# A change to a kernel

A Trainium2 kernel in raw Bass. Each change is traced through the code before it is run; then its result is given, and at the end why.

## The inputs

From the reference program:

~~~python
D_MODEL = 1024
BATCH = 1
SEQ = 128
DEPTH = 2
DEC_BATCH = 1
DEC_SEQ = 512
PAST_LEN = 128
GRID_W = 64
POS_BASE = 10000.0
EPS = 1e-6
A_HEADS = 4
A_DK = 128
A_DV = 128
A_DIM = A_HEADS * A_DV
SHORT_CONV = 7
CHUNK = 64
B_CH = D_MODEL // 2
B_CONV = 31
MIX_WIDTH = A_DIM + B_CH
P_AB = 4 * A_DIM + 4 * A_HEADS + 2 * B_CH
C_GROUPS = 8
PEER_HEADS = 8
PEER_KEYS = 128
PEER_N = PEER_KEYS * PEER_KEYS
PEER_DK = 128
PEER_TOPK = 16
PEER_BLOCK = 128
kernel_name = 'hybrid_deltanet_conformer_fnet_peer_diffusion_step'
F32 = jnp.float32
_drawn_inputs = setup_inputs
def setup_inputs(seed: int = 0) -> dict:
    key = jax.random.key(seed)
    ks = jax.random.split(key, 32)
    ne = (DEPTH + 1) // 2
    no = DEPTH // 2
    nrm = lambda i, shape, scale: jax.random.normal(ks[i], shape, F32) * scale
    dt = jnp.exp(jax.random.uniform(ks[12], (ne, 2, A_HEADS), F32, math.log(1e-3), math.log(0.1)))
    return {
        'x_prompt': nrm(0, (BATCH, SEQ, D_MODEL), 1.0),
        'x_sample': nrm(1, (DEC_BATCH, DEC_SEQ, D_MODEL), 1.0),
        'state_delta': nrm(2, (DEC_BATCH, ne, 2, A_HEADS, A_DK, A_DV), 0.1),
        'c': nrm(3, (DEC_BATCH, D_MODEL), 1.0),
        'c_ctx': nrm(4, (D_MODEL,), 1.0),
        'ada_w': nrm(5, (DEPTH, D_MODEL, 6 * D_MODEL), 0.5 * D_MODEL ** -0.5),
        'ada_b': nrm(6, (DEPTH, 6 * D_MODEL), 0.02),
        'norm1_g': 1.0 + nrm(7, (DEPTH, D_MODEL), 0.02),
        'norm2_g': 1.0 + nrm(8, (DEPTH, D_MODEL), 0.02),
        'w_in_ab': nrm(9, (ne, D_MODEL, P_AB), D_MODEL ** -0.5),
        'conv_qkv_w': nrm(10, (ne, SHORT_CONV, 3 * A_DIM), SHORT_CONV ** -0.5),
        'a_log': jnp.log(jax.random.uniform(ks[11], (ne, 2, A_HEADS), F32, 1.0, 16.0)),
        'dt_bias': dt + jnp.log(-jnp.expm1(-dt)),
        'delta_norm_g': 1.0 + nrm(13, (ne, A_DV), 0.02),
        'conf_dw_w': nrm(14, (ne, B_CONV, B_CH), B_CONV ** -0.5),
        'conf_dw_b': nrm(15, (ne, B_CH), 0.02),
        'conf_ln_g': 1.0 + nrm(16, (ne, B_CH), 0.02),
        'conf_ln_b': nrm(17, (ne, B_CH), 0.02),
        'w_out_ab': nrm(18, (ne, MIX_WIDTH, D_MODEL), MIX_WIDTH ** -0.5),
        'w_out_c': nrm(19, (no, D_MODEL, D_MODEL), D_MODEL ** -0.5),
        'peer_wq': nrm(20, (DEPTH, D_MODEL, PEER_HEADS * 2 * PEER_DK), D_MODEL ** -0.5),
        'peer_k1': nrm(21, (DEPTH, PEER_HEADS, PEER_KEYS, PEER_DK), PEER_DK ** -0.5),
        'peer_k2': nrm(22, (DEPTH, PEER_HEADS, PEER_KEYS, PEER_DK), PEER_DK ** -0.5),
        'peer_u': nrm(23, (DEPTH, PEER_N, D_MODEL), D_MODEL ** -0.5),
        'peer_v': nrm(24, (DEPTH, PEER_N, D_MODEL), 0.5),
        'final_norm_g': 1.0 + nrm(25, (D_MODEL,), 0.02),
    }
def setup_inputs(seed=0):
    import zlib
    import numpy as np
    out = dict(_drawn_inputs(seed))
    spreads = {}
    factors = {'state_delta': 5.589,
     'norm2_g': 19.276,
     'delta_norm_g': 75.809,
     'conf_dw_b': 5.543,
     'conf_ln_g': 74.504,
     'conf_ln_b': 75.687,
     'final_norm_g': 23.697}
    for name, (base, spread) in spreads.items():
        noise = np.random.default_rng([zlib.crc32(name.encode()), seed]).standard_normal(out[name].shape)
        drawn = base * np.exp(spread * noise) if base else spread * noise
        out[name] = jnp.asarray(drawn.astype(out[name].dtype))
    for name, factor in factors.items():
        out[name] = (out[name] * factor).astype(out[name].dtype)
    return out
~~~

## The kernel

This version passes the check below. Parts that the changes do not touch are left out, as marked.

~~~python
from contextlib import ExitStack
import numpy as np
import concourse.bass as bass
from concourse import mybir
F32 = mybir.dt.float32
F32R = mybir.dt.float32r
U32 = mybir.dt.uint32
ALU = mybir.AluOpType
ACT = mybir.ActivationFunctionType
AX = mybir.AxisListType
P = 128
D = 1024
NC = D // P
S_CTX, S_DEC = 128, 512
T = S_CTX + S_DEC
TILES = T // P
SEGS = ((0, S_CTX), (S_CTX, T))
HALF = T // 2
# ... lines 19 to 21 left out
HEADS = 4
# ... lines 23 to 27 left out
LEN_A = T + 3 * PAD_A
LEN_B = T + 3 * PAD_B
B_CH = D // 2
PEER_HEADS = 8
TOPK = 16
NSC = 2 * PEER_HEADS
# ... lines 34 to 37 left out
class Sems:
    def __init__(self, nc, stage):
        self.nc, self.stage, self.taken = nc, stage, []
    def __call__(self, name):
        self.taken.append(self.nc.alloc_semaphore(f"{self.stage}_{name}"))
# ... lines 43 to 46 left out
class Steps:
    def __init__(self, eng, sem):
        self.eng, self.sem, self.n = eng, sem, 0
    def done(self, ins):
        ins.then_inc(self.sem, 1)
        self.n += 1
        return self.n
    def wait(self, n=None):
        self.eng.wait_ge(self.sem, self.n if n is None else n)
    def link(self, ins):
        self.done(ins)
        self.wait()
class LoopSteps(Steps):
# ... lines 60 to 62 left out
    def wait(self, n=None):
        self.eng.wait_ge(self.sem, self.t * self.per + (self.n if n is None else n))
# ... lines 65 to 69 left out
def load_stage(nc, m, d):
    sm = Sems(nc, "load")
    loaded, added = sm("loaded"), sm("added")
    with nc.sbuf_tensor("pos", [P, NC, S_DEC], F32) as pos:
# ... lines 74 to 88 left out
SLAB = 512
SLABS = 6 * D // SLAB
WINDOW = 2 * (2 * SLABS - 1)
class Modulation:
    def __init__(self, nc, sm, es, m, d, l, first, count):
        self.nc, self.m, self.d, self.l, self.first, self.count = nc, m, d, l, first, count
        self.full, self.used = ([sm(f"slab_{x}{j}") for j in range(2)] for x in ("full", "used"))
        self.rows_ready, self.turned, self.steps = sm("rows_ready"), sm("mod_turned"), sm("mod_steps")
        self.slab = es.enter_context(nc.sbuf_tensor(f"slab{l}{first}", [P, 2, NC, SLAB], F32))
        self.rows = es.enter_context(nc.sbuf_tensor(f"modrows{l}{first}", [P, SLAB], F32))
# ... lines 99 to 123 left out
    def finish(self, dve):
        m, l, b = self.m, self.l, SLAB // P
        st = Steps(dve, self.steps)
        dve.wait_ge(self.turned, 1)
        cols = slice(b * self.first, b * (self.first + self.count))
        st.link(self.nc.vector.tensor_tensor(
            m["mod"][:, l].rearrange("p a c k -> p (a c) k")[:, cols].rearrange("p (n b) k -> p b n k", b=b),
            self.mod_ps[:].rearrange("p b (n k) -> p b n k", k=2),
            m["adab"][:, l, cols].rearrange("p (n b) -> p b n", b=b).unsqueeze(3).to_broadcast([P, b, self.count, 2]), ALU.add))
        parts = range(self.first * SLAB // D, (self.first + self.count) * SLAB // D)
        for n in range(2):
            if 1 + 3 * n in parts:
                st.link(self.nc.vector.scalar_tensor_tensor(
                    out=m["amul"][:, l, n], in0=m["mod"][:, l, 1 + 3 * n], scalar=1.0,
                    in1=m["gains"][:, 2 * l + n, :].unsqueeze(2).to_broadcast([P, NC, 2]), op0=ALU.add, op1=ALU.mult))
def ada_stage(nc, m, d):
    sm = Sems(nc, "ada")
# ... lines 141 to 169 left out
        for (a, b), ps in zip(SEGS, psums):
            mm = nc.tensor.matmul(ps[:, 0:b - a], ones[:], sq[:, c % 2, a:b], start=c == 0, stop=c == n - 1)
        mm.then_inc(sq_used, 1)
def norm_stage(nc, m, tag, mul, add, out):
    sm = Sems(nc, tag)
    sq_ready, sq_used, var_ready, std_ready, steps = (sm(x) for x in ("sq_ready", "sq_used", "var_ready", "std_ready", "steps"))
# ... lines 176 to 178 left out
    with nc.sbuf_tensor(tag + "sq", [P, 2, T], F32) as sq, nc.sbuf_tensor(tag + "var", [P, T], F32) as var, \
            nc.sbuf_tensor(tag + "rstd", [P, T], F32) as rstd, nc.sbuf_tensor(tag + "xn", [P, 2, T], F32) as xn, \
            nc.sbuf_tensor(tag + "h", [P, 2, T], F32) as h, \
            nc.psum_tensor(tag + "ssA", [P, 128], F32) as ssA, nc.psum_tensor(tag + "ssB", [P, 512], F32) as ssB:
# ... lines 183 to 242 left out
def block_products(nc, ps, j, whi, wlo, hi, lo, beside=()):
# ... lines 244 to 254 left out
def project_stage(nc, tag, w_dram, nb, hi, lo, on_act, evacuate, store=None, beside=None):
    sm = Sems(nc, tag)
    raw_full, hi_done, split, mm_done, evac_done = (
        [sm(f"{x}{j}") for j in range(2)] for x in ("raw_full", "hi_done", "split", "mm_done", "evac_done"))
    stored = [sm(f"stored{j}") for j in range(2)] if store is not None else None
    n_it = nb // 2
    other = beside(sm) if beside else None
    with nc.sbuf_tensor(tag + "raw", [P, 2, NC * P], F32) as raw, nc.sbuf_tensor(tag + "whi", [P, 2, NC * P], F32R) as whi, \
            nc.sbuf_tensor(tag + "wlo", [P, 2, NC * P], F32R) as wlo, \
            nc.psum_tensor(tag + "ps0", [P, 2, 512], F32) as ps0, nc.psum_tensor(tag + "ps1", [P, 2, 512], F32) as ps1:
        psums = (ps0, ps1)
        def take(eng, i, j):
            eng.wait_ge(mm_done[j], i + 2)
            if store is not None:
                eng.wait_ge(stored[j], (i + 1) * 16)
            eng.nop(nofuse=True)
            evacuate(i * 2 + j, j, psums[j]).then_inc(evac_done[j], 1)
            if store is not None:
                hold(eng, evac_done[j], i + 2)
                buf, dram = store
                eng.dma_start(dram[bass.ds(i * 2 + j, 1)].rearrange("o p n -> p (o n)"), buf[:, j]).then_inc(stored[j], 16)
        with nc.Block() as block:
            @block.sync
            def _(sp):
                credit(sp, split + mm_done + evac_done)
                if store is not None:
                    credit(sp, stored, 16)
                if other:
                    other.load(sp)
                with sp.Fori(0, n_it) as i:
                    for j in range(2):
                        hold(sp, split[j], i + 1)
                        sp.dma_start(raw[:, j], w_dram[bass.ds(i * 2 + j, 1)].rearrange("o p n -> p (o n)")).then_inc(raw_full[j], 16)
            @block.scalar
            def _(act):
                def split_hi(i, j):
                    act.wait_ge(raw_full[j], (i + 1) * 16)
                    act.wait_ge(mm_done[j], i + 1)
                    nc.scalar.copy(whi[:, j, :], raw[:, j, :]).then_inc(hi_done[j], 1)
                if on_act:
                    run_ahead(act, n_it, split_hi, lambda i, j: take(act, i, j))
                    for x in stored or ():
                        act.wait_ge(x, 16 * (n_it + 1))
                else:
                    with act.Fori(0, n_it) as i:
                        for j in range(2):
                            split_hi(i, j)
            @block.vector
            def _(dve):
                def split_lo(i, j):
                    dve.wait_ge(hi_done[j], i + 1)
                    nc.vector.tensor_tensor(wlo[:, j, :], raw[:, j, :], whi[:, j, :].bitcast(F32), ALU.subtract).then_inc(split[j], 1)
                if on_act:
                    if other:
                        other.start(dve)
                    with dve.Fori(0, n_it) as i:
                        for j in range(2):
                            split_lo(i, j)
                            if other:
                                other.step(dve, i, j)
                    if other:
                        other.finish(dve, n_it)
                else:
                    run_ahead(dve, n_it, split_lo, lambda i, j: take(dve, i, j))
            @block.tensor
            def _(pe):
                with pe.Fori(0, n_it) as i:
                    for j in range(2):
                        pe.wait_ge(split[j], i + 2)
                        pe.wait_ge(evac_done[j], i + 1)
                        block_products(nc, psums[j], j, whi, wlo, hi, lo).then_inc(mm_done[j], 1)
    sm.close()
def copy_out(nc, dst, first=0):
    def evacuate(n, j, ps):
        return nc.scalar.copy(halves(dst[:, bass.ds(n + first, 1), :].rearrange("p o t -> p (o t)")), ps[:, :, 0:HALF])
    return evacuate
def add_to_x(nc, m, gate):
    def evacuate(n, j, ps):
        for half, a, b, k in PIECES:
            x = m["xT"][:, bass.ds(n, 1), a:b].rearrange("p o t -> p (o t)")
            g = gate[:, bass.ds(n, 1), k:k + 1].rearrange("p o t -> p (o t)")
            last = nc.vector.scalar_tensor_tensor(out=x, in0=ps[:, half, a - half * HALF:b - half * HALF], scalar=g, in1=x,
                                                  op0=ALU.mult, op1=ALU.add)
        return last
# ... lines 339 to 367 stand in the diff
        qt = shelf[:, 0:NSC * P].rearrange("p (n t) -> p n t", t=P)
        sc = shelf[:, NSC * P:2 * NSC * P]
        hrow = shelf[:, 2 * NSC * P:2 * NSC * P + D]
# ... lines 371 to 523 stand in the diff
            for n in range(PAIRS):
                if n >= RING:
                    pool.wait_ge(dot_done, n - RING + 1)
                nc.gpsimd.indirect_dma_start(out=ring[:, n % RING, :], out_offset=None, in_=table,
                                             in_offset=bass.IndirectOffsetOnAxis(ap=eidx[:, n:n + 1], axis=0)).then_inc(row_full[n % RING], 16)
        @block.vector
        def _(dve):
            v = nc.vector
# ... lines 532 to 548 stand in the diff
                    st.done(v.max(out_v[:, h, 0:8], values))
                st.wait()
                for values, _, h in pairs:
                    st.done(v.max_index(out_i[:, h, 0:8], out_v[:, h, 0:8], values))
                for values, scratch, h in pairs:
                    st.done(v.match_replace(scratch, out_v[:, h, 0:8], values, NEG))
                st.wait()
                for _, scratch, h in pairs:
                    st.done(v.max(out_v[:, h, 8:16], scratch))
# ... lines 558 to 620 stand in the diff
                    dve.wait_ge(row_full[n % RING], 16 * (n // RING + 1))
                    v.tensor_tensor_reduce(ring[:, n % RING, :], ring[:, n % RING, :], hrow, 1.0, 0.0, ALU.mult, ALU.add,
                                           ew[:, n:n + 1]).then_inc(dot_done, 1)
            dve.wait_ge(gelu_done, 1)
            v.tensor_tensor(ew[:], ew[:], eg[:], ALU.mult).then_inc(weighed, 1)
            dve.wait_ge(weighed, 1)
    sm.close()
def experts_out_stage(nc, m, tag, v_dram, g_dram, a_dram, x_dram, gate, eidx, ew):
    sm = Sems(nc, tag)
    v_full, ga_full, row_full = ([sm(f"{x}{j}") for j in range(3)] for x in ("v_full", "ga_full", "row_full"))
    x_full, v_hi, v_lo, w_ready, w_hi, w_lo, mm_done, chunk_done, added, axpy, turned, joined = (
        sm(x) for x in ("x_full", "v_hi", "v_lo", "w_ready", "w_hi", "w_lo", "mm_done", "chunk_done", "added", "axpy", "turned",
                        "joined"))
    with ExitStack() as es:
        sb = lambda n, shape, dt=F32: es.enter_context(nc.sbuf_tensor(tag + n, shape, dt))
        raw = sb("raw", [P, 3, D])
        vhi, vlo = sb("vhi", [P, 3, D], F32R), sb("vlo", [P, 3, D], F32R)
        ga = sb("ga", [P, 3, 2, S_DEC])
        w = sb("w", [P, 3, S_DEC])
        whi, wlo = sb("whi", [P, 3, S_DEC], F32R), sb("wlo", [P, 3, S_DEC], F32R)
        ring, acc = sb("ring", [P, 3, D]), sb("acc", [P, 2, D])
        psums = [es.enter_context(nc.psum_tensor(f"{tag}ps{c}", [P, S_DEC], F32)) for c in range(NC)]
        ident = m["mats"][:, IDENT, :]
        block = es.enter_context(nc.Block())
        @block.sync
        def _(sp):
            for s in range(P):
                if s >= 3:
                    sp.wait_ge(v_lo, s - 2)
                sp.dma_start(raw[:, s % 3], v_dram[s * P:(s + 1) * P, :]).then_inc(v_full[s % 3], 16)
                if s >= 3:
                    sp.wait_ge(w_ready, s - 2)
                for k, src in enumerate((g_dram, a_dram)):
                    sp.dma_start(ga[:, s % 3, k], src[s]).then_inc(ga_full[s % 3], 16)
                if s == 4:
                    sp.dma_start(m["xT"][:], x_dram).then_inc(x_full, 16)
        @block.scalar
        def _(act):
            for s in range(P):
                act.wait_ge(v_full[s % 3], 16 * (s // 3 + 1))
                if s >= 3:
                    act.wait_ge(mm_done, s - 2)
                nc.scalar.copy(vhi[:, s % 3, :], raw[:, s % 3, :]).then_inc(v_hi, 1)
                act.wait_ge(w_ready, s + 1)
                nc.scalar.copy(whi[:, s % 3, :], w[:, s % 3, :]).then_inc(w_hi, 1)
        @block.gpsimd
        def _(pool):
            def gather(n):
                if n >= 3:
                    pool.wait_ge(axpy, n - 2)
                nc.gpsimd.indirect_dma_start(out=ring[:, n % 3, :], out_offset=None, in_=v_dram,
                                             in_offset=bass.IndirectOffsetOnAxis(ap=eidx[:, n:n + 1], axis=0)).then_inc(row_full[n % 3], 16)
            for s in range(P):
                pool.wait_ge(v_hi, s + 1)
                nc.gpsimd.tensor_tensor(vlo[:, s % 3, :], raw[:, s % 3, :], vhi[:, s % 3, :].bitcast(F32), ALU.subtract).then_inc(v_lo, 1)
                gather(s)
        @block.vector
        def _(dve):
            v = nc.vector
            def product(s):
                dve.wait_ge(ga_full[s % 3], 32 * (s // 3 + 1))
                if s >= 3:
# ... lines 683 to 685 left out
            for s in range(P):
# ... lines 687 to 689 left out
                v.tensor_tensor(wlo[:, s % 3, :], w[:, s % 3, :], whi[:, s % 3, :].bitcast(F32), ALU.subtract).then_inc(w_lo, 1)
                if s >= 1:
                    n = s - 1
                    dve.wait_ge(row_full[n % 3], 16 * (n // 3 + 1))
                    if n < 2:
                        v.tensor_scalar(acc[:, n, :], ring[:, n % 3, :], ew[:, n:n + 1], None, ALU.mult).then_inc(axpy, 1)
                    else:
                        dve.wait_ge(axpy, n - 1)
                        v.scalar_tensor_tensor(out=acc[:, n % 2, :], in0=ring[:, n % 3, :], scalar=ew[:, n:n + 1], in1=acc[:, n % 2, :],
                                               op0=ALU.mult, op1=ALU.add).then_inc(axpy, 1)
            n = PAIRS - 1
            dve.wait_ge(row_full[n % 3], 16 * (n // 3 + 1))
            dve.wait_ge(axpy, n - 1)
            v.scalar_tensor_tensor(out=acc[:, n % 2, :], in0=ring[:, n % 3, :], scalar=ew[:, n:n + 1], in1=acc[:, n % 2, :],
                                   op0=ALU.mult, op1=ALU.add).then_inc(axpy, 1)
            dve.wait_ge(axpy, PAIRS)
            v.tensor_tensor(acc[:, 0, :], acc[:, 0, :], acc[:, 1, :], ALU.add).then_inc(joined, 1)
# ... lines 707 to 737 left out
IDENT, IOTA, INCL, NMATS = 0, 1, 2, 4
STRICT, LEVEL = 0, 2
NMASKS = LEVEL + 2 * LEVELS
def constants():
    r, c = np.arange(P)[:, None], np.arange(P)[None, :]
    mats = [r == c, np.broadcast_to(c, (P, P)), r <= c, r >= c, r < c, r > c]
    for level in range(LEVELS):
        s = 1 << level
        pair = r // (2 * s) == c // (2 * s)
# ... lines 747 to 752 left out
def decay_stage(nc, m, d, hi, lo, lg, beta, gcol):
    sm = Sems(nc, "decay")
    full, wsplit, rows_made, rows_taken, made, steps, act_steps, summed = (
        sm(x) for x in ("full", "wsplit", "rows_made", "rows_taken", "made", "steps", "act_steps", "summed"))
    K = 4 * HEADS
    with nc.sbuf_tensor("wab", [P, NC, 16], F32) as wab, nc.sbuf_tensor("wabhi", [P, NC, 16], F32R) as wabhi, \
            nc.sbuf_tensor("wablo", [P, NC, 16], F32R) as wablo, nc.sbuf_tensor("alog", [P, 2, 8], F32) as alog, \
            nc.sbuf_tensor("alpha", [P, TILES, 8], F32) as alpha, nc.sbuf_tensor("abuf", [P, 3, TILES, 8], F32) as abuf, \
            nc.sbuf_tensor("abrows", [P, T], F32) as rows, nc.psum_tensor("abT", [P, 2, 512], F32) as abT, \
            nc.psum_tensor("abps", [P, TILES, 16], F32) as abps, nc.psum_tensor("gps", [P, TILES, 8], F32) as gps:
# ... lines 763 to 816 left out
class ShortConvolution:
    def __init__(self, nc, sm, d, src, dst, w):
        self.nc, self.d, self.src, self.dst, self.w = nc, d, src, dst, w
# ... lines 820 to 827 left out
    def step(self, dve, i, j):
        v, n = self.nc.vector, LEN_A - TAPS_A + 1
        half = (TAPS_A + 1) // 2
        for tap in range(j * half, min((j + 1) * half, TAPS_A)):
            if tap:
                hold(dve, self.conv, i * (2 * TAPS_A) + 2 * tap)
            for e in range(2):
                b = bass.ds(i * 2 + e, 1)
                flat = lambda ap: ap.rearrange("p o t -> p (o t)")
# ... lines 837 to 839 left out
                else:
                    ins = v.scalar_tensor_tensor(out=out, in0=x, scalar=wt, in1=out, op0=ALU.mult, op1=ALU.add)
                ins.then_inc(self.conv, 1)
    def finish(self, dve, n_it):
        dve.wait_ge(self.conv, n_it * 2 * TAPS_A)
EARLY_TAPS = 3
def qkv_norm_stage(nc, m, d, dst, zc, z, hh, acc, w):
    conf = zc[:, HEADS:, :]
    N_B = B_CH // P
    sm = Sems(nc, "conv")
# ... lines 850 to 852 left out
        sm(x) for x in ("sq_ready", "sq_used", "var_ready", "std_ready", "inv_ready", "normed", "silued"))
    with nc.sbuf_tensor("csq", [P, 2, N], F32) as sq, \
            nc.sbuf_tensor("cvar", [P, 2, T], F32) as var, nc.sbuf_tensor("cstd", [P, 2, T], F32) as std, \
            nc.psum_tensor("cA", [P, 512], F32) as cA, nc.psum_tensor("cB", [P, 512], F32) as cB, \
            nc.psum_tensor("cC", [P, 512], F32) as cC, nc.psum_tensor("cD", [P, 512], F32) as cD, \
            ExitStack() as es:
        psums = ((cA, cB), (cC, cD))
# ... lines 860 to 924 left out
class ConformerConvolution:
# ... lines 926 to 928 left out
    def gate(self, dve, conf):
# ... lines 930 to 938 left out
    def taps(self, dve, taps):
        v, nb, n = self.nc.vector, B_CH // P, LEN_B - TAPS_B + 1
        for tap in taps:
            for b in range(nb):
# ... lines 943 to 947 left out
                else:
                    ins = v.scalar_tensor_tensor(out=out, in0=x, scalar=wt, in1=out, op0=ALU.mult, op1=ALU.add)
                ins.then_inc(self.sem, 1)
                self.n += 1
def conformer_stage(nc, m, d, out, hh, acc, w, hi, lo, first):
    sm = Sems(nc, "conf")
    NB = B_CH // P
    N = LEN_B - TAPS_B + 1
    taps_done, sq_ready, sq_used, steps, act_steps, sum_done, centred, var_done, scaled, split = (
        sm(x) for x in ("taps_done", "sq_ready", "sq_used", "steps", "act_steps", "sum_done", "centred",
                        "var_done", "scaled", "split"))
    with nc.sbuf_tensor("bsq", [P, 2, N], F32) as sq, \
            nc.sbuf_tensor("bmean", [P, N], F32) as mean, nc.sbuf_tensor("brstd", [P, N], F32) as rstd, \
            nc.psum_tensor("bA", [P, 512], F32) as bA, nc.psum_tensor("bB", [P, 512], F32) as bB, \
# ... lines 962 to 1039 left out
def tokens_stage(nc, m, qkv, tok):
    sm = Sems(nc, "tok")
    made, taken = ([sm(f"{x}{j}") for j in range(2)] for x in ("made", "taken"))
    with nc.psum_tensor("tA", [P, HEADS, P], F32) as tA, nc.psum_tensor("tB", [P, HEADS, P], F32) as tB:
# ... lines 1044 to 1062 left out
def delta_stage(nc, m, d, qkv, tok, lg, beta, gcol, o_acc, state_out):
    sm = Sems(nc, "delta")
# ... lines 1065 to 1070 left out
    with ExitStack() as es:
        sb = lambda n, shape, dt=F32: es.enter_context(nc.sbuf_tensor("dl_" + n, shape, dt))
        lgb, betab = sb("lgb", [P, DH, P]), sb("betab", [P, DH, P])
        egbc, dt_, nm, pt = sb("egbc", [P, DH, P]), sb("dt", [P, DH, P]), sb("nm", [P, DH, P]), sb("pt", [P, DH, P])
        X, Z, Qt = sb("X", [P, DH, P]), sb("Z", [P, DH, P]), sb("Qt", [P, DH, P])
# ... lines 1076 to 1078 left out
        gl, kd, eg, egl, beg = (sb(n, [P, DH]) for n in ("gl", "kd", "eg", "egl", "beg"))
# ... lines 1080 to 1082 left out
        ident = m["mats"][:, IDENT, :]
# ... lines 1084 to 1275 left out
def gated_norm_stage(nc, m, o_acc, z, hi, lo):
    sm = Sems(nc, "onorm")
    sq_ready, made, var_ready, std_ready, steps, out_ready, hi_ready, root_used = (
        sm(x) for x in ("sq_ready", "made", "var_ready", "std_ready", "steps", "out_ready", "hi_ready", "root_used"))
    with nc.sbuf_tensor("osq", [P, HEADS, T], F32) as sq, nc.sbuf_tensor("ovar", [P, HEADS, T], F32) as var, \
            nc.psum_tensor("oA", [P, 512], F32) as oA, nc.psum_tensor("oB", [P, 512], F32) as oB:
# ... lines 1282 to 1320 left out
    sm = Sems(nc, "dft")
    full, dhi, dlo, one_mm, one_hi, one_lo, two_mm, two_hi, two_lo, two_out = (
        sm(x) for x in ("full", "dhi", "dlo", "one_mm", "one_hi", "one_lo", "two_mm", "two_hi", "two_lo", "two_out"))
# ... lines 1324 to 1326 left out
        sb = lambda n, shape, dt=F32: es.enter_context(nc.sbuf_tensor("ft_" + n, shape, dt))
# ... lines 1328 to 1407 left out
        sb = lambda es, n, shape, dt=F32: es.enter_context(nc.sbuf_tensor(n, shape, dt))
# ... lines 1409 to 1418 left out
        g_dram = nc.dram_tensor("g_scratch", [P, P, S_DEC], F32, kind="Internal").ap()
        a_dram = nc.dram_tensor("a_scratch", [P, P, S_DEC], F32, kind="Internal").ap()
# ... lines 1421 to 1448 left out
        sb = lambda e, n, shape, dt=F32: e.enter_context(nc.sbuf_tensor(n, shape, dt))
# ... lines 1450 to 1483 left out
    with nc.sbuf_tensor(tag + "eidx", [P, P], U32) as eidx, nc.sbuf_tensor(tag + "ew", [P, P], F32) as ew, \
            nc.sbuf_tensor(tag + "eg", [P, P], F32) as eg:
# ... lines 1486 to 1521 left out
    keys = np.stack([g(peer_k1), g(peer_k2)], 2)
# ... lines 1523 to 1562 left out
~~~

## The check

Each version is built for the chip and then run in the instruction-level simulator with its race detector on. The run must end, and the outputs must be finite and agree with the reference within bounds. A version can fail by a data race, a semaphore race, a deadlock, NaN or inf, wrong values, a read of memory that it has not written, or a refusal by the build. The simulator fills memory that was never written with NaN and refuses most reads of bytes that still belong to an earlier tile. The race detector takes semaphore waits and drains, with what follows from them, as order. Queue order serves between TensorE's matmuls and transposes, except in the row-tile case below; on another engine it does not order a compute instruction's write after an earlier compute instruction's read, whatever the distance. It also counts as data races, when nothing orders them, two engines on one PSUM bank and 32-partition quadrant, reads included; two matmuls from different row tiles of one tiling mode into one bank and quadrant; and two Pool instructions in which different Q7 cores both read or both write the same 16 partitions, the cores being counted from each operand's start partition. A wait on an engine's compute instruction covers its earlier compute instructions. Most reads of SBUF or PSUM bytes last written under another tensor's name are refused, padding included.

## Change 1, to the kernel above

~~~diff
--- before.py
+++ after.py
@@ -339,29 +339,52 @@
     return evacuate
 QUAD = 4
 NQ = P // QUAD
+DEC_TILES = S_DEC // P
+NQUADS = NQ * DEC_TILES
+HALF_QUADS = NQ // 2
+HALF_TOK = P // 2
 STORES = 4
-DEC_TILES = S_DEC // P
-PRE = 16
-PER = (P - PRE) // DEC_TILES
-ROUTE = [1] + [PRE + PER * k for k in range(DEC_TILES)]
-FIRST_QUADS = 13
-QUADS = 3
+WIN = 23
+W0 = 32
+SCORES = [1, 15] + [W0 + WIN * k for k in range(DEC_TILES - 1)]
+WINDOWS = [W0 + WIN * k for k in range(DEC_TILES)]
 PAIRS = P
 RING = 3
+def quad_plan():
+    plan = [[] for _ in range(P)]
+    for k, w in enumerate(WINDOWS):
+        for q in range(NQ):
+            plan[w + q * WIN // NQ].append(k * NQ + q)
+    return plan
+def route_plan(n_tasks):
+    plan = [[] for _ in range(P)]
+    for k, s in enumerate(SCORES):
+        span = (12, 11)[k] if k < 2 else WIN - 6
+        for i in range(n_tasks):
+            plan[s + 2 + i * span // n_tasks].append((k, i))
+    return plan
+def dot_plan():
+    plan, n = [[] for _ in range(P)], 0
+    for b in range(W0, P):
+        for _ in range(2 if b >= P - (PAIRS - (P - W0)) else 1):
+            plan[b].append(n)
+            n += 1
+    assert n == PAIRS, n
+    return plan
 def experts_in_stage(nc, m, tag, d, l, hi, lo, q_dram, a_dram, g_dram, x_dram, eidx, ew, eg):
     sm = Sems(nc, tag)
-    raw_full, stored, row_full = ([sm(f"{x}{j}") for j in range(n)] for x, n in (("raw_full", 3), ("stored", 2), ("row_full", RING)))
+    raw_full, stored, row_full = ([sm(f"{x}{j}") for j in range(n)] for x, n in (("raw_full", 2), ("stored", 2), ("row_full", RING)))
     hi_done, lo_done, mm_done, act_done = (sm(x) for x in ("hi_done", "lo_done", "mm_done", "act_done"))
     spilled, keys_full, q_full, scored, s_taken, exp_ready, exp_done, ready, turned, t_taken, g_stored = (
         sm(x) for x in ("spilled", "keys_full", "q_full", "scored", "s_taken", "exp_ready", "exp_done", "ready", "turned",
                         "t_taken", "g_stored"))
-    one1, one2, made, taken, steps, cand_used = (sm(x) for x in ("one1", "one2", "made", "taken", "steps", "cand_used"))
+    one1, far, one2, made, taken, steps, cand_used = (sm(x) for x in ("one1", "far", "one2", "made", "taken", "steps", "cand_used"))
     h_turned, h_taken, listed, dot_done, gelu_done, weighed = (
         sm(x) for x in ("h_turned", "h_taken", "listed", "dot_done", "gelu_done", "weighed"))
     table = d[f"urows{l}"]
     with ExitStack() as es:
         sb = lambda n, shape, dt=F32: es.enter_context(nc.sbuf_tensor(tag + n, shape, dt))
-        raw = sb("raw", [P, 3, D])
+        raw = sb("raw", [P, 2, D])
         whi, wlo = sb("whi", [P, 3, D], F32R), sb("wlo", [P, 3, D], F32R)
         a_out = sb("a_out", [P, 2, S_DEC])
         shelf = m["xT"][:].rearrange("p c t -> p (c t)")
@@ -371,153 +394,192 @@
         eq = sc.rearrange("p (n a) -> p n a", a=TOPK)
         cand = sb("cand", [P, PEER_HEADS, TOPK * TOPK])
         keys = cand[:].rearrange("p h (n k) -> p (h n) k", k=P)
+        idx = cand[:, 0, :].bitcast(U32).rearrange("p (n a) -> p n a", a=TOPK)
         rest = sb("rest", [P, 2, 2 * P])
-        val, idx, idxf = sb("val", [P, NSC, TOPK]), sb("idx", [P, NSC, TOPK], U32), sb("idxf", [P, NSC, TOPK])
-        sv, si = sb("sv", [P, PEER_HEADS, TOPK]), sb("si", [P, PEER_HEADS, TOPK], U32)
-        pick = sb("pick", [P, 2, P], U32)
+        val, idxf = sb("val", [P, NSC, TOPK]), sb("idxf", [P, NSC, TOPK])
+        pick = val[:].rearrange("p n a -> p (n a)").bitcast(U32).rearrange("p (w n) -> p w n", w=2)
         pickf = rest[:, 0, :].rearrange("p (w n) -> p w n", w=2)
         rows = sb("rows", [P, 2, P])
+        si = rows[:, 0, :].bitcast(U32).rearrange("p (h k) -> p h k", h=PEER_HEADS)
+        sv = rows[:, 1, :].rearrange("p (h k) -> p h k", h=PEER_HEADS)
         ex, gate = sb("ex", [P, PEER_HEADS, TOPK]), sb("gate", [P, PEER_HEADS, TOPK])
         den, rden = sb("den", [P, PEER_HEADS]), sb("rden", [P, PEER_HEADS])
-        tops = sb("tops", [P, 3, P])
-        oh1, oh2 = sb("oh1", [P, 2, QUAD, P]), sb("oh2", [P, 2, QUAD, P])
-        g = sb("g", [P, P, P])
+        tops = sb("tops", [P, 2, 4, P])
+        oh1, oh2 = sb("oh1", [P, 3, QUAD, P]), sb("oh2", [P, 3, QUAD, P])
+        g = [sb(f"g{j}", [P, P, HALF_TOK]) for j in range(2)]
         ring = sb("ring", [P, RING, D])
-        psums = [es.enter_context(nc.psum_tensor(f"{tag}ps{j}", [P, S_DEC], F32)) for j in range(4)]
+        psums = [es.enter_context(nc.psum_tensor(f"{tag}ps{j}", [P, S_DEC], F32)) for j in range(2)]
+        pairs_ps = [es.enter_context(nc.psum_tensor(f"{tag}pair{k}", [P, QUAD, P], F32)) for k in range(2)]
         bank = [es.enter_context(nc.psum_tensor(f"{tag}bank{k}", [P, QUAD, P], F32)) for k in range(4)]
         ident, iota = m["mats"][:, IDENT, :], m["mats"][:, IOTA, :]
         block = es.enter_context(nc.Block())
-        def place(b):
-            k = 0 if b < PRE else 1 + (b - PRE) // PER
-            return k, b - ROUTE[k]
-        def quads(r):
-            return range(QUADS * (r - FIRST_QUADS), min(QUADS * (r - FIRST_QUADS + 1), NQ)) if r >= FIRST_QUADS else range(0)
-        dots = [[] for _ in range(P + 3)]
-        n = 0
-        for b in range(PRE, P):
-            for _ in range(2 if place(b)[1] in (0, 12, 24, 26) else 1):
-                dots[b].append(n)
-                n += 1
-        assert n == PAIRS, n
+        quads, routes, dots = quad_plan(), route_plan(21), dot_plan()
         @block.sync
         def _(sp):
             sp.dma_start(x_dram, m["xT"][:]).then_inc(spilled, 16)
             def load(b):
-                if b >= 3:
-                    sp.wait_ge(lo_done, b - 2)
-                sp.dma_start(raw[:, b % 3], d["u"][l][b]).then_inc(raw_full[b % 3], 16)
-            def load_scores(k):
+                if b >= 2:
+                    sp.wait_ge(lo_done, b - 1)
+                sp.dma_start(raw[:, b % 2], d["u"][l][b]).then_inc(raw_full[b % 2], 16)
+            def load_keys(k):
                 if k:
                     sp.wait_ge(cand_used, k)
                 sp.dma_start(keys, d["keys"][l]).then_inc(keys_full, 16)
+            def load_q(k):
                 if k:
                     sp.wait_ge(scored, k)
                 else:
                     sp.wait_ge(spilled, 16)
                 sp.dma_start(qt, q_dram[:, :, k * P:(k + 1) * P].rearrange("h p t -> p h t")).then_inc(q_full, 16)
             load(0)
-            load_scores(0)
             load(1)
+            load_keys(0)
+            load_q(0)
             for b in range(2, P):
                 load(b)
-                k, r = place(b)
-                if r == 12 and k < DEC_TILES:
-                    load_scores(k + 1)
+                for k in range(1, DEC_TILES + 1):
+                    if b == SCORES[k - 1] + 6:
+                        load_q(k)
+                    if b == SCORES[k] - (0 if k < 3 else 3):
+                        load_keys(k)
         @block.tensor
         def _(pe):
             for c in range(NC):
                 for x in (hi, lo):
                     mm = nc.tensor.matmul(bank[c // 4][:, c % 4, :], x[:, c, 0:S_CTX].bitcast(F32), ident, start=x is hi, stop=x is lo)
             mm.then_inc(h_turned, 1)
-            def quad(k, q):
-                n = (k - 1) * NQ + q
+            def quad(n):
                 pe.wait_ge(one1, n + 1)
                 pe.wait_ge(one2, n + 1)
                 if n >= 2:
                     pe.wait_ge(taken, n - 1)
                 for e in range(QUAD):
-                    mm = nc.tensor.matmul(bank[q % 2][:, e, :], oh1[:, q % 2, e, :], oh2[:, q % 2, e, :], start=True, stop=True)
+                    mm = nc.tensor.matmul(pairs_ps[n % 2][:, e, :], oh1[:, n % 3, e, :], oh2[:, n % 3, e, :], start=True, stop=True)
                 mm.then_inc(made, 1)
             for b in range(P):
-                k, r = place(b)
-                todo = list(quads(r)) if k else []
+                todo = list(quads[b])
                 pe.wait_ge(lo_done, b + 1)
-                if b >= 4:
-                    pe.wait_ge(act_done, b - 3)
+                if b >= 2:
+                    pe.wait_ge(act_done, b - 1)
                 for c in range(NC):
-                    if todo and c in (1, 4, 7):
-                        quad(k, todo.pop(0))
+                    if todo and c in (2, 6):
+                        quad(todo.pop(0))
                     for n, (x, y) in enumerate(((whi, hi), (whi, lo), (wlo, hi))):
-                        mm = nc.tensor.matmul(psums[b % 4][:], x[:, b % 3, c * P:(c + 1) * P], y[:, c, S_CTX:T],
+                        mm = nc.tensor.matmul(psums[b % 2][:], x[:, b % 3, c * P:(c + 1) * P], y[:, c, S_CTX:T],
                                               start=c == 0 and n == 0, stop=c == NC - 1 and n == 2)
                 mm.then_inc(mm_done, 1)
-                if r == 0:
-                    pe.wait_ge(keys_full, 16 * (k + 1))
-                    pe.wait_ge(q_full, 16 * (k + 1))
-                    pe.wait_ge(h_taken, 2)
-                    if k > 1:
-                        pe.wait_ge(taken, (k - 1) * NQ)
-                        pe.wait_ge(t_taken, k - 1)
-                    if k:
-                        pe.wait_ge(s_taken, 4 * k)
-                    for h in range(NSC):
-                        mm = nc.tensor.matmul(bank[h // 4][:, h % 4, :], qt[:, h, :], keys[:, h, :], start=True, stop=True)
-                    mm.then_inc(scored, 1)
-                if r == 12 and k:
-                    pe.wait_ge(ready, k + 1)
-                    for w, src in enumerate((rows[:, 0, :], rows[:, 1, :], gate[:].rearrange("p h k -> p (h k)"))):
-                        mm = nc.tensor.transpose(bank[2][:, w, :], src, ident)
-                    mm.then_inc(turned, 1)
+                for k in range(DEC_TILES + 1):
+                    if b == SCORES[k]:
+                        pe.wait_ge(keys_full, 16 * (k + 1))
+                        pe.wait_ge(q_full, 16 * (k + 1))
+                        pe.wait_ge(h_taken, 2)
+                        if k > 1:
+                            pe.wait_ge(t_taken, 2 * (k - 1))
+                        if k:
+                            pe.wait_ge(s_taken, 4 * k)
+                        for h in range(NSC):
+                            mm = nc.tensor.matmul(bank[h // 4][:, h % 4, :], qt[:, h, :], keys[:, h, :], start=True, stop=True)
+                        mm.then_inc(scored, 1)
+                    if k and b == WINDOWS[k - 1] - 4:
+                        pe.wait_ge(ready, k + 1)
+                        for w, src in enumerate((rows[:, 0, :], rows[:, 1, :], gate[:].rearrange("p h k -> p (h k)"))):
+                            mm = nc.tensor.transpose(bank[2][:, w, :], src, ident)
+                        mm.then_inc(turned, 1)
         @block.scalar
         def _(act):
             def split_hi(b):
-                act.wait_ge(raw_full[b % 3], 16 * (b // 3 + 1))
+                act.wait_ge(raw_full[b % 2], 16 * (b // 2 + 1))
                 if b >= 3:
                     act.wait_ge(mm_done, b - 2)
-                nc.scalar.copy(whi[:, b % 3, :], raw[:, b % 3, :]).then_inc(hi_done, 1)
+                nc.scalar.copy(whi[:, b % 3, :], raw[:, b % 2, :]).then_inc(hi_done, 1)
+            def distances(n):
+                if n < NQUADS:
+                    k, t0 = n // NQ, n % NQ * QUAD
+                    if n % NQ == 0:
+                        act.wait_ge(t_taken, 2 * (k + 1))
+                    if n >= 3:
+                        act.wait_ge(made, n - 2)
+                    for e in range(QUAD):
+                        last = nc.scalar.activation(oh2[:, n % 3, e, :], iota, ACT.Abs, bias=tops[:, k % 2, 0, t0 + e:t0 + e + 1], scale=-1.0)
+                    last.then_inc(far, 1)
+            def gated_one_hots(n):
+                if n < NQUADS:
+                    k, t0 = n // NQ, n % NQ * QUAD
+                    act.wait_ge(far, n + 1)
+                    for e in range(QUAD):
+                        last = nc.scalar.activation(oh2[:, n % 3, e, :], oh2[:, n % 3, e, :], ACT.Relu,
+                                                    bias=tops[:, k % 2, 2, t0 + e:t0 + e + 1], scale=tops[:, k % 2, 3, t0 + e:t0 + e + 1])
+                    last.then_inc(one2, 1)
+            def take(n):
+                h, t0 = n // HALF_QUADS, n % HALF_QUADS * QUAD
+                if n % HALF_QUADS == 0 and h >= 2:
+                    act.wait_ge(g_stored, 16 * STORES * (h - 1))
+                act.wait_ge(made, n + 1)
+                nc.scalar.copy(g[h % 2][:, :, t0:t0 + QUAD].rearrange("p i t -> p t i"), pairs_ps[n % 2][:]).then_inc(taken, 1)
+            def store_half(h, s):
+                i0, t0 = s * (P // STORES), h * HALF_TOK
+                act.wait_ge(taken, (h + 1) * HALF_QUADS)
+                act.dma_start(g_dram[i0:i0 + P // STORES, :, t0:t0 + HALF_TOK].rearrange("i p t -> p i t"),
+                              g[h % 2][:, i0:i0 + P // STORES]).then_inc(g_stored, 16)
+            def finish(b):
+                act.wait_ge(mm_done, b + 1)
+                if b >= 2:
+                    act.wait_ge(stored[b % 2], 16 * (b // 2))
+                nc.scalar.activation(a_out[:, b % 2, :], psums[b % 2][:], ACT.Gelu_apprx_tanh).then_inc(act_done, 1)
+            def store(b):
+                act.wait_ge(act_done, b + 1)
+                act.dma_start(a_dram[b], a_out[:, b % 2]).then_inc(stored[b % 2], 16)
             split_hi(0)
+            split_hi(1)
             act.wait_ge(h_turned, 1)
             act.wait_ge(spilled, 16)
             for j in range(2):
                 nc.scalar.copy(hrow[:, j * 512:(j + 1) * 512], bank[j][:].rearrange("p a b -> p (a b)")).then_inc(h_taken, 1)
-            split_hi(1)
-            for b in range(P):
-                k, r = place(b)
+            halves_due = []
+            for b in range(P + 1):
+                if b:
+                    finish(b - 1)
                 if b + 2 < P:
                     split_hi(b + 2)
-                if r == FIRST_QUADS and k > 1:
-                    act.wait_ge(g_stored, (k - 1) * (16 * STORES))
-                for q in quads(r) if k else ():
-                    act.wait_ge(made, (k - 1) * NQ + q + 1)
-                    nc.scalar.copy(g[:, :, q * QUAD:(q + 1) * QUAD].rearrange("p i t -> p t i"), bank[q % 2][:]).then_inc(taken, 1)
-                act.wait_ge(mm_done, b + 1)
-                if b >= 2:
-                    act.wait_ge(stored[b % 2], 16 * (b // 2))
-                nc.scalar.activation(a_out[:, b % 2, :], psums[b % 4][:], ACT.Gelu_apprx_tanh).then_inc(act_done, 1)
-                act.wait_ge(act_done, b + 1)
-                act.dma_start(a_dram[b], a_out[:, b % 2]).then_inc(stored[b % 2], 16)
-                if r == 0:
-                    act.wait_ge(scored, k + 1)
-                    if k:
-                        act.wait_ge(ready, k)
-                    for j in range(4):
-                        nc.scalar.copy(sc[:, j * 512:(j + 1) * 512], bank[j][:].rearrange("p a b -> p (a b)")).then_inc(s_taken, 1)
-                if r == 9:
+                if b:
+                    store(b - 1)
+                if b == P:
+                    break
+                for k in range(DEC_TILES + 1):
+                    if b == SCORES[k] + 1:
+                        act.wait_ge(scored, k + 1)
+                        if k:
+                            act.wait_ge(ready, k)
+                        for j in range(4):
+                            nc.scalar.copy(sc[:, j * 512:(j + 1) * 512], bank[j][:].rearrange("p a b -> p (a b)")).then_inc(s_taken, 1)
+                if any(i == 14 for _, i in routes[b]):
+                    k = routes[b][0][0]
                     act.wait_ge(exp_ready, k + 1)
                     nc.scalar.activation(ex[:], ex[:], ACT.Exp).then_inc(exp_done, 1)
-                if r == 12 and k:
-                    act.wait_ge(turned, k)
-                    nc.scalar.copy(tops[:], bank[2][:, 0:3, :]).then_inc(t_taken, 1)
-                if k and r >= PER - STORES:
-                    act.wait_ge(taken, k * NQ)
-                    i0 = (r - PER + STORES) * (P // STORES)
-                    i1 = i0 + P // STORES
-                    act.dma_start(g_dram[i0:i1, :, (k - 1) * P:k * P].rearrange("i p t -> p i t"), g[:, i0:i1]).then_inc(g_stored, 16)
+                for k in range(DEC_TILES):
+                    if b == WINDOWS[k] - 3:
+                        act.wait_ge(turned, k + 1)
+                        nc.scalar.copy(tops[:, k % 2, 0:3, :], bank[2][:, 0:3, :]).then_inc(t_taken, 1)
+                        nc.scalar.mul(tops[:, k % 2, 3, :], bank[2][:, 2, :], -1.0).then_inc(t_taken, 1)
+                if b == W0 - 1:
+                    distances(0)
+                    distances(1)
+                    gated_one_hots(0)
+                for h, s in halves_due[:1]:
+                    store_half(h, s)
+                del halves_due[:1]
+                for n in quads[b]:
+                    distances(n + 2)
+                    gated_one_hots(n + 1)
+                    take(n)
+                    if n % HALF_QUADS == HALF_QUADS - 1:
+                        halves_due += [(n // HALF_QUADS, s) for s in range(STORES)]
+            assert not halves_due
             act.wait_ge(dot_done, PAIRS)
             nc.scalar.activation(ew[:], ew[:], ACT.Gelu_apprx_tanh).then_inc(gelu_done, 1)
             for j in range(2):
                 act.wait_ge(stored[j], 16 * (P // 2))
-            act.wait_ge(g_stored, 16 * STORES * DEC_TILES)
+            act.wait_ge(g_stored, 16 * STORES * 2 * DEC_TILES)
         @block.gpsimd
         def _(pool):
             pool.wait_ge(listed, 1)
@@ -532,17 +594,16 @@
             st = Steps(dve, steps)
             def split_lo(b):
                 dve.wait_ge(hi_done, b + 1)
-                v.tensor_tensor(wlo[:, b % 3, :], raw[:, b % 3, :], whi[:, b % 3, :].bitcast(F32), ALU.subtract).then_inc(lo_done, 1)
-            def one_hots(k, q):
-                j, n, t0 = q % 2, (k - 1) * NQ + q, q * QUAD
-                if n >= 2:
-                    dve.wait_ge(made, n - 1)
-                v.tensor_tensor(oh1[:, j], iota.unsqueeze(1).to_broadcast([P, QUAD, P]),
-                                tops[:, 1, t0:t0 + QUAD].unsqueeze(2).to_broadcast([P, QUAD, P]), ALU.is_equal).then_inc(one1, 1)
-                for e in range(QUAD):
-                    last = v.tensor_scalar(oh2[:, j, e, :], iota, tops[:, 0, t0 + e:t0 + e + 1], tops[:, 2, t0 + e:t0 + e + 1],
-                                           ALU.is_equal, ALU.mult)
-                last.then_inc(one2, 1)
+                v.tensor_tensor(wlo[:, b % 3, :], raw[:, b % 2, :], whi[:, b % 3, :].bitcast(F32), ALU.subtract).then_inc(lo_done, 1)
+            def plain_one_hots(n):
+                if n < NQUADS:
+                    k, t0 = n // NQ, n % NQ * QUAD
+                    if n % NQ == 0:
+                        dve.wait_ge(t_taken, 2 * (k + 1))
+                    if n >= 3:
+                        dve.wait_ge(made, n - 2)
+                    v.tensor_tensor(oh1[:, n % 3], iota.unsqueeze(1).to_broadcast([P, QUAD, P]),
+                                    tops[:, k % 2, 1, t0:t0 + QUAD].unsqueeze(2).to_broadcast([P, QUAD, P]), ALU.is_equal).then_inc(one1, 1)
             def top16(source, h0, out_v, out_i):
                 pairs = [(source(h0 + e), rest[:, e, 0:source(h0 + e).shape[-1]], h0 + e) for e in range(2)]
                 for values, _, h in pairs:
@@ -558,63 +619,71 @@
                 st.wait()
                 for _, scratch, h in pairs:
                     st.done(v.max_index(out_i[:, h, 8:16], out_v[:, h, 8:16], scratch))
-            def choose(k, w):
-                st.link(v.tensor_tensor(eq, pickf[:, w, :].unsqueeze(2).to_broadcast([P, P, TOPK]),
-                                        iota[:, 0:TOPK].unsqueeze(1).to_broadcast([P, P, TOPK]), ALU.is_equal))
+            def candidates(k):
+                st.wait()
+                st.link(v.tensor_copy(idxf[:], idx))
+                v1 = val[:, 0:NSC:2, :].unsqueeze(3).to_broadcast([P, PEER_HEADS, TOPK, TOPK])
+                v2 = val[:, 1:NSC:2, :].unsqueeze(2).to_broadcast([P, PEER_HEADS, TOPK, TOPK])
+                st.link(v.tensor_tensor(cand[:].rearrange("p h (a b) -> p h a b", a=TOPK), v1, v2, ALU.add))
+            def picks(k):
+                st.wait()
+                v.tensor_tensor(ex[:], sv, sv[:, :, 0:1].to_broadcast([P, PEER_HEADS, TOPK]), ALU.subtract).then_inc(exp_ready, 1)
+                flat = rows[:, 0, :].bitcast(U32)
+                st.done(v.tensor_single_scalar(pick[:, 0, :], flat, 4, op=ALU.logical_shift_right))
+                st.link(v.tensor_single_scalar(pick[:, 1, :], flat, TOPK - 1, op=ALU.bitwise_and))
+                st.link(v.tensor_copy(pickf, pick))
+                dve.sem_inc(cand_used, 1)
+            def choose(k, w, part):
                 eq4 = eq.rearrange("p (h k) a -> p h k a", h=PEER_HEADS)
-                st.link(v.tensor_tensor(eq4, eq4, idxf[:, w:NSC:2, :].unsqueeze(2).to_broadcast([P, PEER_HEADS, TOPK, TOPK]), ALU.mult))
-                if w == 0 and k > 1:
-                    dve.wait_ge(turned, k - 1)
-                st.link(v.tensor_reduce(rows[:, w, :], eq, AX.X, ALU.add))
-            def route(k, r):
-                if r == 1:
+                if part == 0:
+                    st.link(v.tensor_tensor(eq, pickf[:, w, :].unsqueeze(2).to_broadcast([P, P, TOPK]),
+                                            iota[:, 0:TOPK].unsqueeze(1).to_broadcast([P, P, TOPK]), ALU.is_equal))
+                if part == 1:
+                    st.link(v.tensor_tensor(eq4, eq4, idxf[:, w:NSC:2, :].unsqueeze(2).to_broadcast([P, PEER_HEADS, TOPK, TOPK]), ALU.mult))
+                if part == 2:
+                    if w == 0:
+                        dve.wait_ge(exp_ready, k + 1)
+                    st.link(v.tensor_reduce(rows[:, w, :], eq, AX.X, ALU.add))
+            def gates(k):
+                dve.wait_ge(exp_done, k + 1)
+                st.link(v.tensor_reduce(den[:], ex[:], AX.X, ALU.add))
+                st.link(v.reciprocal(rden[:], den[:]))
+                out = gate[:] if k else eg[:].rearrange("p (h k) -> p h k", h=PEER_HEADS)
+                v.tensor_tensor(out, ex[:], rden[:].unsqueeze(2).to_broadcast([P, PEER_HEADS, TOPK]), ALU.mult).then_inc(ready, 1)
+                if k == 0:
+                    v.scalar_tensor_tensor(out=eidx[:], in0=rows[:, 0, :], scalar=float(P), in1=rows[:, 1, :],
+                                           op0=ALU.mult, op1=ALU.add).then_inc(listed, 1)
+            def route(k, i):
+                if i == 0:
                     dve.wait_ge(s_taken, 4 * (k + 1))
-                if 1 <= r <= 4:
-                    for h in range(4 * (r - 1), 4 * r, 2):
-                        top16(lambda h: sc[:, h * P:(h + 1) * P], h, val, idx)
-                if r == 5:
-                    st.wait()
-                    st.done(v.tensor_copy(idxf[:], idx[:]))
-                    v1 = val[:, 0:NSC:2, :].unsqueeze(3).to_broadcast([P, PEER_HEADS, TOPK, TOPK])
-                    v2 = val[:, 1:NSC:2, :].unsqueeze(2).to_broadcast([P, PEER_HEADS, TOPK, TOPK])
-                    dve.wait_ge(scored, k + 1)
-                    st.link(v.tensor_tensor(cand[:].rearrange("p h (a b) -> p h a b", a=TOPK), v1, v2, ALU.add))
-                if 5 <= r <= 8:
-                    top16(lambda h: cand[:, h, :], 2 * (r - 5), sv, si)
-                if r == 9:
-                    st.wait()
-                    v.tensor_tensor(ex[:], sv[:], sv[:, :, 0:1].to_broadcast([P, PEER_HEADS, TOPK]), ALU.subtract).then_inc(exp_ready, 1)
-                    flat = si[:].rearrange("p h k -> p (h k)")
-                    st.done(v.tensor_single_scalar(pick[:, 0, :], flat, 4, op=ALU.logical_shift_right))
-                    st.link(v.tensor_single_scalar(pick[:, 1, :], flat, TOPK - 1, op=ALU.bitwise_and))
-                    st.done(v.tensor_copy(pickf, pick[:]))
-                    st.wait()
-                    dve.sem_inc(cand_used, 1)
-                if r in (10, 11):
-                    choose(k, r - 10)
-                if r == 11:
-                    dve.wait_ge(exp_done, k + 1)
-                    st.link(v.tensor_reduce(den[:], ex[:], AX.X, ALU.add))
-                    st.link(v.reciprocal(rden[:], den[:]))
-                    out = gate[:] if k else eg[:].rearrange("p (h k) -> p h k", h=PEER_HEADS)
-                    v.tensor_tensor(out, ex[:], rden[:].unsqueeze(2).to_broadcast([P, PEER_HEADS, TOPK]), ALU.mult).then_inc(ready, 1)
-                    if k == 0:
-                        v.scalar_tensor_tensor(out=eidx[:], in0=rows[:, 0, :], scalar=float(P), in1=rows[:, 1, :],
-                                               op0=ALU.mult, op1=ALU.add).then_inc(listed, 1)
+                    if k > 1:
+                        dve.wait_ge(turned, k - 1)
+                if i < 8:
+                    top16(lambda h: sc[:, h * P:(h + 1) * P], 2 * i, val, idx)
+                elif i == 8:
+                    candidates(k)
+                    if k == 1:
+                        dve.wait_ge(listed, 1)
+                elif i < 13:
+                    top16(lambda h: cand[:, h, :], 2 * (i - 9), sv, si)
+                elif i == 13:
+                    picks(k)
+                elif i < 20:
+                    choose(k, (i - 14) // 3, (i - 14) % 3)
+                else:
+                    gates(k)
             split_lo(0)
+            split_lo(1)
             for b in range(P):
-                k, r = place(b)
-                if r == FIRST_QUADS and k:
-                    dve.wait_ge(t_taken, k)
-                if k:
-                    for q in quads(r)[:1]:
-                        one_hots(k, q)
-                if b + 1 < P:
-                    split_lo(b + 1)
-                if k:
-                    for q in quads(r)[1:]:
-                        one_hots(k, q)
-                route(k, r)
+                if b + 2 < P:
+                    split_lo(b + 2)
+                if b == W0 - 1:
+                    plain_one_hots(0)
+                    plain_one_hots(1)
+                for n in quads[b]:
+                    plain_one_hots(n + 2)
+                for k, i in routes[b]:
+                    route(k, i)
                 for n in dots[b]:
                     if n == 0:
                         dve.wait_ge(h_taken, 2)
~~~

### Trace

1. The diff in order.
   - Constants and plans: SCORES, WINDOWS, `quad_plan`, `route_plan`, `dot_plan` replace `place`/PRE/PER.
   - Semaphores: `far` added, `raw_full` cut to 2.
   - Buffers: `raw` 3→2 slots; `idx` inside `cand`, `pick` inside `val`, `si`/`sv` inside `rows`; `tops` [P,2,4,P]; `oh1`/`oh2` 3 slots; `g` two half-tile buffers.
   - PSUM: `psums` 2, new `pairs_ps` 2, `bank` 4.
   - Sync: `load`, `load_keys`, `load_q` reordered.
   - Tensor: quads, scores, transposes moved to planned batches.
   - Scalar: one-hots by Abs and Relu, `take`, `store_half`, `finish`, `store`.
   - Vector: `plain_one_hots`, route cut into 21 tasks.

2. Plans by hand. SCORES = [1,15,32,55,78], WINDOWS = [32,55,78,101]. Routes run in batches 3–14, 17–27, 34–50, 57–73, 80–96. Transposes come at 28, 51, 74, 97, each after its `ready`. The last quad, n=127, falls in batch 101+22 = 123. Dots: 64 single batches and 32 doubled give 128, so the assert holds.

3. Space. PSUM: 2+2+4 tiles of 2 KiB fill exactly eight banks. SBUF: raw −4 KiB, idx/sv/si/pick −3, tops +2.5, one-hots +4, g unchanged at 64 KiB. The net is −0.5 KiB, so nothing grows.

4. Does the two-slot `raw` get overwritten early? `load(b)` waits `lo_done` ≥ b−1, so `split_lo(b-2)`, which itself waited for `hi_done`, has finished. For b=2 that is `split_lo(0)`. Only one load is outstanding per `raw_full[j]`. `whi[b%3]` waits `mm_done` b−2, and `psums[b%2]` waits `act_done` b−1. Closed.

5. `idx` in `cand`, which also holds `keys`: route task 0 waits `s_taken` 4(k+1), which follows `scored`, so the key reads are over. `candidates` links the copy to `idxf` before writing `cand`. The next key load waits `cand_used` k, raised after the picks. All writes go under `cand`. Closed.

6. `si`/`sv` in `rows`: could the transposes still be reading when top16 writes? For k>1 task 0 waits `turned` k−1; for k=1 task 8 waits `listed`. The `rows` reduce at w=0 follows the linked `pick` reads, and `exp_ready` covers the `sv` read before w=1. `pick` over `val` follows the candidate add, which was linked. `ex` is rewritten only after later `steps` waits that cover the earlier gate multiply. Closed.

7. One-hots. Abs gives |idx − iota|; Relu(gate − gate·dist) gives gate at 0 and 0 elsewhere, with the negative gate held in `tops[...,3,:]`. The values agree with the former product. SBUF pointer bias and scale operands are legal by the Trainium skill (ScalarE: Activation LUTs). `oh1`/`oh2` slot n%3 waits `made` n−2, that is quad n−3. `tops` for tile 2 is written at batch 75 into half 0, after Act waited on `made` for all tile 0 quads, which in turn waited on `one1`. Closed.

8. Deadlock. At batch 32 quad 0 needs `one2` ≥ 1, issued at Act batch 31; `distances(2)` passes without a `made` wait; `take(0)` waits quad 0. In general `distances(n+2)` needs quad n−1, and `gated_one_hots(n+1)` is issued before `take(n)` blocks. At batch 52 Act waits `turned` 2, from PE batch 51, which needs DVE batch 50. SP at b=52 waits `cand_used` 3, raised in DVE batch 44. Each wait points backwards, so no cycle appears.

9. `bank[2]`: scores k>1 wait `t_taken` 2(k−1), both reads of the previous transpose. `pairs_ps[n%2]` waits `taken` n−1. Closed on order and bank.

10. `g` halves. Question: does `act.wait_ge(g_stored, 16 * STORES * (h - 1))` prove that half h−2 has left `g[h%2]`? Quads 0–15 end in batch 32+10 = 42, so `store_half(0,0..3)` go out in batches 43–46. Quads 16–31 end in batch 32+22 = 54, and `halves_due` then holds (1,0)..(1,3).

11. Batch 55: the lines `for h, s in halves_due[:1]: store_half(h, s)` stand before `for n in quads[b]`. So `store_half(1,0)` is issued first, then `take(32)`, with h=2, waits `g_stored` ≥ 64. Issued by then are five DMAs: four of half 0 (64) and one of half 1 (16), 80 in all. No wait on `g_stored` precedes this one, so nothing forces half 0's four to have landed before the fifth can increment.

12. Could queue order save it? The Trainium skill (DMA: Bandwidth & Descriptors) states that completion is not FIFO per issuing engine, and that two DMAs in flight sharing a semaphore let a later one's engine increments fill an earlier one's count. So 64 can be reached with part of `store_half(1,0)` standing in for a missing increment of half 0. `take(32)` would then overwrite `g[0]` while a half 0 store may still be reading it.

13. The same occurs at every later half. For h=3, n=48 is in batch 66, where (2,0) is issued before the wait for 128 with 144 issued. The former code waited `(k - 1) * (16 * STORES)` with exactly that many increments issued, so its count was unambiguous. The final wait of 512 is exact. The other DMA semaphores, `stored`, `raw_full` and `row_full`, are split per slot, and `q_full`, `keys_full` and `spilled` have one DMA in flight each.

14. Weighing: values, space, aliases and waits elsewhere hold. The `g_stored` wait in `take` can be met by different increments on any schedule, since issue order is fixed in the Act program. The `g[0]` overwrite is the data side of the same fault, but the ambiguous wait comes first. The forecast is a semaphore race on `g_stored` at batch 55.

Verdict before the run: it fails with a semaphore race (chance of passing: 10 in 100).

### Result

The version passed the check. It also gave the right result on a Trainium2 chip.

## Why change 1 passed

A near version deadlocked:

~~~text
DeadlockException: Deadlock detected!
simulate(): machine quiescent with 5 timeline(s) still parked — deadlock:
  Core 0: ACT waits for an instruction of its own.
  The program has branches, so an instruction said to be still to come may never run.
  Core 0: ACT is stuck at I-10754 (EventSemaphore, just before kernel.py:503): p0u_t_taken (Sem120) is 2 and must be >= 4. ACT I-10775 (TensorCopy, kernel.py:562) would add 1, but comes 15 instructions after this wait, on the same engine; 5 more instructions would add to it.
[cut]
~~~

From that version to this one:

~~~diff
--- before.py
+++ after.py
@@ -346,5 +346,5 @@
 STORES = 4
 WIN = 23
-W0 = 30
+W0 = 32
 SCORES = [1, 15] + [W0 + WIN * k for k in range(DEC_TILES - 1)]
 WINDOWS = [W0 + WIN * k for k in range(DEC_TILES)]
@@ -360,5 +360,5 @@
     plan = [[] for _ in range(P)]
     for k, s in enumerate(SCORES):
-        span = 12 if k < 2 else WIN - 4
+        span = (12, 11)[k] if k < 2 else WIN - 6
         for i in range(n_tasks):
             plan[s + 2 + i * span // n_tasks].append((k, i))
@@ -481,5 +481,5 @@
                             mm = nc.tensor.matmul(bank[h // 4][:, h % 4, :], qt[:, h, :], keys[:, h, :], start=True, stop=True)
                         mm.then_inc(scored, 1)
-                    if k and b == WINDOWS[k - 1] - 2:
+                    if k and b == WINDOWS[k - 1] - 4:
                         pe.wait_ge(ready, k + 1)
                         for w, src in enumerate((rows[:, 0, :], rows[:, 1, :], gate[:].rearrange("p h k -> p (h k)"))):
@@ -558,12 +558,12 @@
                     nc.scalar.activation(ex[:], ex[:], ACT.Exp).then_inc(exp_done, 1)
                 for k in range(DEC_TILES):
-                    if b == WINDOWS[k] - 1:
+                    if b == WINDOWS[k] - 3:
                         act.wait_ge(turned, k + 1)
                         nc.scalar.copy(tops[:, k % 2, 0:3, :], bank[2][:, 0:3, :]).then_inc(t_taken, 1)
                         nc.scalar.mul(tops[:, k % 2, 3, :], bank[2][:, 2, :], -1.0).then_inc(t_taken, 1)
-                        if k == 0:
-                            distances(0)
-                            distances(1)
-                            gated_one_hots(0)
+                if b == W0 - 1:
+                    distances(0)
+                    distances(1)
+                    gated_one_hots(0)
                 for h, s in halves_due[:1]:
                     store_half(h, s)
@@ -678,8 +678,7 @@
                 if b + 2 < P:
                     split_lo(b + 2)
-                for k in range(DEC_TILES):
-                    if b == WINDOWS[k] - 1 and k == 0:
-                        plain_one_hots(0)
-                        plain_one_hots(1)
+                if b == W0 - 1:
+                    plain_one_hots(0)
+                    plain_one_hots(1)
                 for n in quads[b]:
                     plain_one_hots(n + 2)
~~~

The tightest place is the crossing from one token tile to the next. `distances(n + 2)` runs two quads ahead, so the loop trip for n=30 calls `distances(32)`, whose `act.wait_ge(t_taken, 2 * (k + 1))` needs 4. Quad 30 falls in batch 32+21 = 53. `if b == WINDOWS[k] - 3:` issues the second tile's two `t_taken` increments in batch 52, earlier on the same engine.

In the near version quad 30 fell in batch 30+21 = 51, and the copy, at `WINDOWS[k] - 1`, in batch 52. Scalar then waited on its own later instruction. The message says this: `p0u_t_taken` "is 2 and must be >= 4", with the increment 15 instructions later on the same engine.

The copy stays in batch 52, while `W0 = 32` moves quad 30 from batch 51 to 53. Counted from its window the copy is two batches earlier, so the transpose, `WINDOWS[k - 1] - 4` = 51, and the gates must be too. Span `WIN - 6` puts task 20 in batch 34+16 = 50.

The `g_stored` wait also holds. `store_half(0,3)` goes out in batch 46 and `store(46)` in batch 47; `finish(48)` in batch 49 waits `stored[0]` ≥ 384, which includes that store. The Trainium skill (DMA: Bandwidth & Descriptors) makes each semaphore write land after all earlier writes of its SDMA engine. Both stores lead with 128 partitions, so k is 16 and half 0 has landed before batch 55. That the race detector follows the same chain is likely; the message does not say.

The trace in hindsight. Step 11 went wrong: "nothing forces half 0's four to have landed before the fifth can increment". Only waits on `g_stored` were searched. `act.wait_ge(stored[b % 2], 16 * (b // 2))` in `finish` runs between batches 46 and 55 and covers a later 16-engine store from the same queue. Step 12 cited the non-FIFO warning but left out the strongly ordered increment on that same page. Step 13's claim for later halves falls likewise: `store_half(1,3)` is in batch 58, and `finish(60)` in batch 61 waits for `store(58)`, before batch 66. Step 14's certainty falls with them.

Step 8 is incomplete. "`distances(n+2)` needs quad n−1" skips the `t_taken` wait at `n % NQ == 0`. Running n=30 by hand would have shown batch 53 against the copy in batch 52, the margin the near version lacked.

To carry over. When work runs ahead across a tile boundary, compare the batch of the first run-ahead wait with the batch that issues its increment on the same engine. Before calling a shared DMA semaphore ambiguous, check whether a wait on a later DMA from the same queue, on the same 16 SDMA engines, already proves the earlier ones landed.
